# A change to a kernel

A Trainium2 kernel in raw Bass. Each change is traced through the code before it is run; then its result is given, and at the end why.

## The inputs

From the reference program:

~~~python
D_MODEL = 2048
BATCH = 1
SEQ = 256
DEPTH = 1
MIX_WIDTH = D_MODEL
FOURIER_WIDTH = MIX_WIDTH // 2
N_FOURIER_GROUPS = 4
FOURIER_GROUP_DIM = FOURIER_WIDTH // N_FOURIER_GROUPS
ATTN_WIDTH = MIX_WIDTH - FOURIER_WIDTH
HEAD_DIM = 128
N_HEADS = ATTN_WIDTH // HEAD_DIM
WINDOW_DILATIONS = ((128, 1), (512, 4), (2048, 16))
D_FF = 4 * D_MODEL
IN_WIDTH = FOURIER_WIDTH + 3 * ATTN_WIDTH
RMS_EPS = 1e-6
CTX_LEN = 256
GRID_W = 64
N_DIR = 2
MIX_WIDTH_2 = D_MODEL
GLA_HEADS = 4
GLA_WIDTH = MIX_WIDTH_2 // 2
GLA_DV = GLA_WIDTH // GLA_HEADS
GLA_DK = GLA_DV // 2
GLA_LR = 16
GLA_NORMALIZER = 16.0
MLSTM_HEADS = 4
MLSTM_WIDTH = MIX_WIDTH_2 - GLA_WIDTH
MLSTM_DV = MLSTM_WIDTH // MLSTM_HEADS
MLSTM_DK = MLSTM_DV // 2
CHUNK = 64
D_FF_2 = 128 * ((8 * D_MODEL // 3 + 127) // 128)
CONV_K = 3
EPS = 1e-6
PROJ_WIDTH = sum(PROJ_SIZES)
PROJ_SPLITS = tuple(int(s) for s in np.cumsum(PROJ_SIZES)[:-1])
_drawn_inputs = setup_inputs
def setup_inputs(seed=0):
    out = dict(first_inputs(seed))
    for name, value in second_inputs(seed + 1).items():
        if name != "x":
            out[name + "_2"] = value
    return out
def setup_inputs(seed=0):
    import zlib
    import numpy as np
    out = dict(_drawn_inputs(seed))
    spreads = {}
    factors = {'norm_mix_g': 3.703,
     'b_mod_2': 2.698,
     'gla_g_norm_2': 3.257,
     'mlstm_g_norm_2': 4.619,
     'conv_b_2': 23.508,
     'norm_mlp_g': 3.173,
     'g_norm2_2': 3.252}
    for name, (base, spread) in spreads.items():
        noise = np.random.default_rng([zlib.crc32(name.encode()), seed]).standard_normal(out[name].shape)
        drawn = base * np.exp(spread * noise) if base else spread * noise
        out[name] = __import__('jax').numpy.asarray(drawn.astype(out[name].dtype))
    for name, factor in factors.items():
        out[name] = (out[name] * factor).astype(out[name].dtype)
    return out
~~~

## The kernel

This version passes the check below. Parts that the changes do not touch are left out, as marked.

~~~python
import numpy as np
import concourse.bass as bass
from concourse import mybir
from contextlib import ExitStack
F32 = mybir.dt.float32
F32R = mybir.dt.float32r
U8 = mybir.dt.uint8
ALU = mybir.AluOpType
ACT = mybir.ActivationFunctionType
AX = mybir.AxisListType
P = 128
TOK = 256
# ... lines 13 to 24 left out
LR = 16
# ... lines 26 to 47 left out
CONST_A = [("ident", P), ("flip", P), ("suf", P), ("pre", P), ("inc_f", P), ("inc_b", P), ("one16", P),
# ... lines 49 to 56 left out
OFF_A, NA = offsets(CONST_A)
# ... lines 58 to 160 left out
def program(nc, t_in, gates_out, out):
# ... lines 162 to 164 left out
    with ctx:
# ... lines 166 to 193 left out
        K = 1024
# ... lines 195 to 197 left out
        def z_at(name, shape, dt, off, in_u=False):
            size = int(np.prod(shape[1:])) * 4
            if in_u:
                assert off + size <= 32 * K
                return at(name, shape, dt, u0 + off)
            assert Z + off + size <= 229344 - 640, (name, Z + off + size - 229344)
            return at(name, shape, dt, Z + off)
# ... lines 205 to 227 left out
        mod_slots3 = [z_at(f"mod_slot3{n}", [P, D], F32, (24 + 8 * n) * K) for n in range(2)]
        mod_slots2 = [z_at(f"mod_slot2{n}", [P, D], F32, (32 + 8 * n) * K) for n in range(2)]
        diag1 = z_at("diag1", [P, TC, P], F32, 45 * K)
        hg = z_at("hg", [P, TC, D], F32, 0, True)
        gfin1 = z_at("gfin1", [P, D], F32, 52 * K)
        gfin = z_at("gfin", [P, D], F32, 40 * K)
        junk1 = z_at("junk1", [P, 512], F32, 70 * K)
        junk2 = z_at("junk2", [P, 512], F32, 80 * K)
        junk = z_at("junk", [P, D], F32, 72 * K)
        xc = z_at("xc", [P, TC, D], F32, 32 * K)
        zc = z_at("zc", [P, TC, 4, 512], F32, 0)
        mvc = z_at("mvc", [P, TC, H, DV + 2], F32, 16 * K)
        zl = z_at("zl", [P, 10, TC, 512], F32, 0)[:, :, :, :].rearrange("p n t c -> p t n c")
        mv = z_at("mv", [P, TC, H, DV + 2], F32, 40 * K)
        LA = z_at("LA", [P, 2064], F32, 48 * K + 64)
        WK = z_at("WK", [P, 4, 512], F32, 24 * K + 64)
        KE = z_at("KE", [P, 4, 512], F32, 32 * K + 64)
        S0 = z_at("S0", [P, 2, H, DV], F32, 57 * K)
        CN = z_at("CN", [P, 2, H, 258], F32, 65 * K)
        wsr = z_at("wsr", [P, KD, 32], F32, 70 * K)
        wsh = z_at("wsh", [P, KD, 32], F32R, 74 * K)
        wsl = z_at("wsl", [P, KD, 32], F32R, 76 * K)
# ... lines 250 to 256 stand in the diff
        sm = z_at("sm", [P, TC, 32], F32, small)
        gm = z_at("gm", [P, TC, 2, 2, 8], F32, small + 256)
        wcol = z_at("wcol", [P, 2, TC, 8], F32, small + 512)
        ebend = z_at("ebend", [P, 2, H], F32, small + 640)
        mctx = z_at("mctx", [8, 4], F32, small + 704)
        kte = z_at("kte", [P, 512], F32, small + 768)
        gcol = z_at("gcol", [P, 2, 2, TC, 8], F32, small + 768 + 2048)
        hden = z_at("hden", [P, 2, TC, 4], F32, small + 1024 + 2048)
        rst = z_at("rst", [P, 4, TC, 8], F32, small + 768)
        bT = z_at("bT", [P, 2, H, TOK], F32, 0, True)
        gqT = z_at("gqT", [P, H, TOK], F32, 8 * K, True)
        gkT = z_at("gkT", [P, H, TOK], F32, 12 * K, True)
        XX = z_at("XX", [P, 2, H, TOK], F32, 16 * K, True)
        ST = z_at("ST", [P, H, TC, P], F32, 24 * K, True)
        EE = z_at("EE", [P, H, TOK], F32, 28 * K, True)
        EEs = [EE[:, :, :], zl[:, :, 0, :]]
        S1 = [z_at("S1a", [P, H, DV], F32, 0, True), z_at("S1b", [P, H, DV], F32, 52 * K)]
        kte1 = z_at("kte1", [P, 512], F32, 50 * K)
        rows = z_at("rows", [8, 11, TOK], F32, 20 * K, True)
        qI = at("qI", [P, 3, TOK], F32, whi0)
        WW = at("WW", [P, 3, 3, P], F32, whi0 + 3 * K)
        identr = at("identr", [P, P], F32R, whi0 + 3 * K + 4608)
# ... lines 279 to 291 left out
        PSA = ctx.enter_context(nc.psum_tensor("PSA", [P, 8, 512], F32))
# ... lines 293 to 304 left out
        ld = {n: sem("ld_" + n) for n in ("ident", "x0", "x1", "const", "vec", "cb", "lev", "wf", "xc", "ws", "wlr", "gf", "bl", "gh", "c", "gs", "gt", "out")}
# ... lines 306 to 318 left out
        blk2 = {n: sem(n) for n in (
            "ws_split", "nar_ready", "nar_done", "glr_ready", "glr_done", "dec_ready", "dec_done",
# ... lines 321 to 325 left out
            "w_act", "qi_done", "ms_ready", "sw_done", "mo_ready", "den_done", "mo_out", "mo_add", "ss_done", "rs_var", "rs_std", "ws_low",
            "y_done", "fin_done", "fin_act", "inv_done")}
        B = blk2
        ident = ca[:, OFF_A["ident"][0]:OFF_A["ident"][0] + P]
# ... lines 330 to 384 left out
        def _(sp):
            def load(dst, src, name):
                sp.dma_start(dst, src).then_inc(ld[name], 16)
# ... lines 388 to 446 left out
            load(ca[:, 0:P], t_in["const_a"][:, 0:P], "ident")
# ... lines 448 to 450 left out
            def store_gate(x, first):
                sp.dma_start(gates_out[x].rearrange("(k p) -> p k", p=P), modT[:, first:first + KD, 0], allow_slow_non_contiguous=True).then_inc(ld["gs"], 16)
            def load_gate(x):
                sp.wait_ge(ld["gs"], 16 * (x + 1))
                load(gtb[:, :], gates_out[x].partition_broadcast(P), "gt")
            def extra(p):
# ... lines 457 to 473 left out
                if p.name == "inC":
# ... lines 475 to 477 left out
                    load(wlr[:, :, :], t_in["w_lr"], "wlr")
# ... lines 479 to 494 left out
            for n, (t, c) in enumerate(LAST):
                sp.wait_ge(B["fin_done"] if n % 2 else B["fin_act"], n // 2 + 1)
                sp.dma_start(out[t * P:(t + 1) * P, c * 1024:(c + 1) * 1024], h[:, t, c * 1024:(c + 1) * 1024]).then_inc(ld["out"], 16)
            sp.wait_ge(ld["out"], 16 * len(LAST))
        @block.tensor
        def _(pe):
# ... lines 501 to 514 left out
                mm.then_inc(tile_used, 1)
            def mod_columns(bank, g, apart=False):
                pe.wait_ge(row_done, g + 1)
                if apart:
                    pe.wait_ge(mini_done, g)
                for c in range(2):
                    mm = pe.matmul(PSA[:, bank, UW + 2 * c:UW + 2 * c + 2], modrow[:, c * P:(c + 1) * P], cA("sel"), start=True, stop=True)
                mm.then_inc(mini_ready, 1)
            def fill_tiles(f, u, bank):
                for t in range(UNIT):
                    q = f.seq0 + UNIT * u + t
                    mod_tile(bank, q % SLOTS, 16 * (q // SLOTS + 1), t)
            def narrow(x, part):
                if part == 0:
                    pe.wait_ge(B["ws_low"], 1)
                    pe.wait_ge(u_ready, 24 + 8 * x)
                    for k in range(KD):
                        mm = product(PSA[0:32, 4, 0:TOK], wsh[:, k, :], wsl[:, k, :], uhi[:, k, :], ulo[:, k, :], k == 0, k == KD - 1)
                    mm.then_inc(B["nar_ready"], 1)
                elif part == 1:
                    pe.wait_ge(B["glr_done"], x + 1)
                    for t in range(TC):
                        mm = pe.transpose(PSA[:, 5, t * 32:(t + 1) * 32], glrT[:, t * P:(t + 1) * P], ident[0:32, 0:32])
# ... lines 538 to 547 stand in the diff
            def stream(p, u0=None, a0=None, between={}):
                def body(i, part):
                    first = isinstance(i, int) and i == 0
                    for b in range(p.blocks):
                        nblk = p.blk0 + b + i * p.blocks
                        b0 = p.bank(b)
                        new = first and b == 0
                        for t in range(p.per_block):
                            if t == 0 and not (isinstance(nblk, int) and nblk < 2):
                                pe.wait_ge(acc_free, nblk - 1)
                            if new and u0 is not None:
                                if p.kind == "tok":
                                    pe.wait_ge(u_ready, u0 + t + 1)
                            if new and a0 is not None:
                                per = 4 if p.name.startswith("dn1") else 2
                                pe.wait_ge(a_ready, a0 + (min(2 * t + 2, p.k) + per - 1) // per)
                            wh, wl = weights(p, i, b, t)
                            if p.kind == "tok":
                                xh, xl = (ahi, alo) if p.name.startswith("dn") else (uhi, ulo)
                                for kk in range(2):
                                    k = 2 * t + kk
                                    if k >= p.k:
                                        continue
# ... lines 571 to 596 left out
            def transposes(j, ns):
                banks = tp_banks(j)
                for n in ns:
# ... lines 600 to 611 left out
                    for kk in range(2):
                        for t in range(TC):
# ... lines 614 to 621 left out
                            if j in (0, 1, 4):
                                mm = pe.transpose(dst, src, ident)
# ... lines 624 to 629 left out
            pe.wait_ge(ld["ident"], 16)
            for t in range(TC):
                pe.wait_ge(ld[f"x{t}"], 16)
            transposes(0, range(4))
            stream(BY["in1"], u0=0, between=rest_of_transposes(BY["in1"], 0))
            pe.wait_ge(ld["const"], 16)
            pe.wait_ge(ld["cb"], 32)
            pe.wait_ge(ld["wf"], 16)
            pe.wait_ge(acc_free, BY["out1"].blk0)
            for s in range(NH + 3):
# ... lines 640 to 671 left out
                if s < NH:
                    if s >= 1:
                        pe.wait_ge(qk_done, s)
                    for n, c0 in enumerate((1024, 2048)):
                        for t in range(TC):
                            mm = pe.transpose(PSA[:, 4, n * TOK + t * P:n * TOK + (t + 1) * P], z1[:, t, c0 + s * DH:c0 + (s + 1) * DH], ident)
# ... lines 678 to 688 left out
                if 0 <= hd < NH:
# ... lines 690 to 692 left out
                    for kc in range(TC):
                        for t in range(TC):
                            mm = pe.transpose(PSA[:, 6, kc * TOK + t * P:kc * TOK + (t + 1) * P], lg[:, hd % 2, t, kc * P:(kc + 1) * P], ident)
# ... lines 696 to 718 left out
            def gate_matrix_rows(x, bank):
                pe.wait_ge(B["gm_done"], x + 1)
                for kind in range(2):
                    for t in range(TC):
                        dst = PSA[0:8, bank, kind * TOK + t * P:kind * TOK + (t + 1) * P]
                        pe.matmul(dst, gm[:, t, 0, kind, :], ident, start=True, stop=False)
# ... lines 725 to 745 left out
            for z in range(2):
                for t in range(TC):
                    mm = pe.transpose(PSA[:, 7, (2 * z + t) * 8:(2 * z + t + 1) * 8], rows[:, 5 + z, t * P:(t + 1) * P], ident[0:8, 0:8])
# ... lines 749 to 777 left out
            def transposed(blk, b0, done):
                for hd in range(H):
                    for t in range(TC):
                        mm = pe.transpose(PSA[:, b0 + hd // 2, (hd % 2) * TOK + t * P:(hd % 2) * TOK + (t + 1) * P],
                                          zl[:, t, blk, hd * DK:(hd + 1) * DK], ident)
# ... lines 783 to 808 left out
            for m in range(2 * LEVELS):
# ... lines 810 to 832 left out
                if m == 7:
                    pe.wait_ge(B["mr_rev"], 2)
                    pe.wait_ge(B["mt_dve"], 1)
                    for w in range(2):
                        for z in range(2):
                            for t in range(TC):
                                c = ((w * 2 + z) * TC + t) * 8
                                mm = pe.transpose(PSA[:, 0, c:c + 8], rows2[:, (5 if w == 0 else 7) + z, t * P:(t + 1) * P], ident[0:8, 0:8])
# ... lines 841 to 847 left out
            def weights_of_head(hd):
                for z in range(2):
                    e = 4 * z + hd
                    pe.matmul(PSA[:, z, 0:384], selr[0:40, e:e + 1].broadcast_to([40, P]), hl[0:40, z, 2 * z:2 * z + 3, :], start=True, stop=False)
                    diag = PSA[:, z, 0:TOK] if z else PSA[:, z, P:3 * P]
                    pe.matmul(diag, identr[:, :], maskr[z][:, :].unsqueeze(1).broadcast_to([P, 2, P]), start=False, stop=True).then_inc(B["arg_ready"], 1)
                for z in range(2):
                    e = 4 * z + hd
                    inter = hl[0:40, z, 0:2, :] if z else hl[0:40, z, 3:5, :]
                    mm = pe.matmul(PSA[:, 5, z * TOK:(z + 1) * TOK], selr[0:40, e:e + 1].broadcast_to([40, P]), inter, start=True, stop=True)
# ... lines 858 to 917 left out
        def _(act):
# ... lines 919 to 928 left out
            def evacuate(p, i, b):
# ... lines 930 to 932 left out
                if p.evac in ("z1", "zc", "zl"):
                    act.wait_ge(tile_used, end)
                    z = {"z1": z1[:, :, :].rearrange("p t (n c) -> p t n c", c=512), "zc": zc, "zl": zl}[p.evac]
                    if p.evac == "z1":
                        if not isinstance(nb, int) or nb == 0:
                            act.wait_ge(diag_done, 2)
                        for t in range(TC):
                            ins = AF(z[:, t, nb, :], PSA[:, b0 + t, :], ACT.Copy, scale=stat[:, 0, 2 + t:3 + t])
                        ins.then_inc(acc_free, 1)
                        return
                    if p.evac == "zl" and nb >= 10:
                        for t in range(TC):
                            ins = AF(mv[:, t, 2 * nb - 20:2 * nb - 18, 0:DV], PSA[:, b0 + t, :].rearrange("p (e d) -> p e d", e=2), ACT.Copy)
                        ins.then_inc(acc_free, 1)
                        return
                    if p.evac == "zc" and nb >= 4:
                        for t in range(TC):
                            ins = AF(mvc[:, t, 2 * nb - 8:2 * nb - 6, 0:DV], PSA[:, b0 + t, :].rearrange("p (e d) -> p e d", e=2), ACT.Copy)
                        ins.then_inc(acc_free, 1)
                        return
                    func = ACT.Copy if p.evac != "zl" or nb // 2 not in (1, 2) else ACT.Silu if nb // 2 == 1 else ACT.Sigmoid
# ... lines 954 to 960 left out
                if p.kind == "feat":
# ... lines 962 to 968 left out
                    AF(low, PSA[:, b0:b0 + p.main // 2, TOK:2 * TOK], ACT.Copy).then_inc(low_copied, 1)
                if p.evac == "up1":
# ... lines 971 to 976 left out
                    AF(ahi[:, :, :].rearrange("p (n f) t -> p n (f t)", f=4)[:, nb, :], sq[:, :], ACT.Copy).then_inc(a_hi, 1)
# ... lines 978 to 982 left out
            def gated_high(p, i, b):
                nb = i * p.blocks + b
                w = 2 if p.main == 8 else 1
                act.wait_ge(sv_done, nb + 1 + A0[p.name])
                if w == 2:
                    dst = ahi[:, :, :].rearrange("p (n f) t -> p n f t", f=2)[:, nb + p.dest // 2, :, :]
                else:
                    dst = ahi[:, p.dest:p.dest + 1, :]
                AF(dst, sv[:, 0:w, :], ACT.Copy).then_inc(a_hi, 1)
            def parts(p):
                return {0: evacuate, 3: gate_silu, 4: gated_high} if p.evac == "up2" else {0: evacuate}
            def at_once(p):
                for piece in parts(p).values():
                    piece(p, p.iters - 1, p.blocks - 1)
            def split(p, i, b, t):
                n = p.main_at(b, t)
                w = TW
                if p.k == 11 and t == p.per_block - 1:
                    w = NBLK
                act.wait_ge(arrived[n % SLOTS], p.plus_tiles(16 * (n // SLOTS + 1), i, 2))
                AF(whi[:, n % SLOTS, 0:w], raw[:, n % SLOTS, 0:w], ACT.Copy).then_inc(hi_done, 1)
            def mod_rows(bank, g, used):
                act.wait_ge(tile_used, used)
                if not isinstance(g, int) or g:
                    act.wait_ge(mini_ready, g)
# ... lines 1008 to 1014 stand in the diff
                    ch.link(AF(TM[:, :], LA[:, :], ACT.Abs))
                elif part == 1:
                    ch.link(AF(TM[:, :], TM[:, :], ACT.Exp, scale=-1.0))
                else:
                    AF(TM[:, :], TM[:, :], ACT.Ln, bias=1.0).then_inc(B["abs_done"], 1)
            def silu_rows():
                act.wait_ge(ld["c"], 32)
                AF(c_all[:, :], c_all[:, :], ACT.Silu)
                AF(cc_all[:, :], cc_all[:, :], ACT.Silu).then_inc(c_silu, 1)
            def c_silu_again():
                act.wait_ge(ld["c"], 48)
                AF(c_all2[:, :], c_all2[:, :], ACT.Silu).then_inc(c_silu, 1)
            def mods_all_used():
                act.wait_ge(mod_used, BY["out2"].mod0)
            def stream(p, first, between={}, early=0, rest={}):
                def body(i, part):
                    for b in range(p.blocks):
                        for t in range(p.per_block):
                            if isinstance(i, int) and i == 0 and b == 0 and t == 0 and -1 in first:
                                first[-1]()
                            if not (isinstance(i, int) and i == 0 and b == 0 and t < early):
                                split(p, i, b, t)
# ... lines 1037 to 1066 left out
            def deviation(s):
# ... lines 1068 to 1071 left out
                AF(stat[:, s, 2:4], stat[:, s, 0:2], ACT.Sqrt, scale=1.0 / D, bias=cst[:, 63:64]).then_inc(stdd, 1)
            def sum_squares(s, src):
                for t in range(TC):
                    if src is h:
                        act.wait_ge(ld[f"x{t}"], 16)
# ... lines 1077 to 1080 left out
            def transposes_hi(j, A, Bc, ns=range(8)):
                banks = tp_banks(j)
                for n in ns:
                    act.wait_ge(tp_ready, 8 * j + n + 1)
                    if A is None:
                        ins = AF(uhi[:, 2 * n:2 * n + 2, :], PSA[:, banks[n], :], ACT.Copy)
                    else:
                        for kk in range(2):
                            k = 2 * n + kk
                            ins = AF(uhi[:, k, :], PSA[:, banks[n], kk * TOK:(kk + 1) * TOK], ACT.Identity,
                                     scale=A[:, k:k + 1], bias=Bc[:, k:k + 1] if Bc is not None else 0.0)
# ... lines 1092 to 1094 left out
            def start():
                act.wait_ge(ld["vec"], 16)
                AF(cst[:, 0:2 * KD].rearrange("p (k w) -> p w k", w=2),
                   vec[:, OFF_V["c"][0]:OFF_V["c"][0] + 2 * KD].rearrange("p (w k) -> p w k", w=2), ACT.Silu).then_inc(silu_done, 1)
            def mix1():
                for s in range(NH + 3):
                    g = s // 2
                    if s % 2 == 0 and g < NG:
# ... lines 1103 to 1105 left out
                        AF(AB[:, g % 2, 0, :], PSA[:, 0, 0:TOK], ACT.Copy).then_inc(fa_act, 1)
                    if s % 2 == 1 and g < NG:
# ... lines 1108 to 1111 left out
                        AF(nv[:, :, :], halves[:, :, EVEN:TOK], ACT.Copy)
                        AF(re[:, :, 0:EVEN:P], halves[:, :, 0:EVEN:P], ACT.Copy).then_inc(fb_act, 1)
                    g = s // 2 - 1
                    if s % 2 == 0 and 0 <= g < NG:
                        act.wait_ge(fc_ready, g + 1)
                        AF(uhi[:, 2 * g:2 * g + 2, :], PSA[:, 3, :], ACT.Copy).then_inc(fc_hi, 1)
                    if s < NH:
# ... lines 1119 to 1121 left out
                        AF(qk[:, s % 2, :], PSA[:, 4, :], ACT.Copy).then_inc(qk_done, 1)
# ... lines 1123 to 1129 left out
                    if 0 <= hd < NH:
# ... lines 1131 to 1133 left out
                        AF(pT[:, hd % 2, :, :], PSA[:, 6, :], ACT.Copy).then_inc(pt_done, 1)
                    hd = s - 3
                    if 0 <= hd < NH:
                        act.wait_ge(o_ready, hd + 1)
                        AF(uhi[:, 8 + hd, :], PSA[:, 7, 0:TOK], ACT.Copy).then_inc(o_hi, 1)
# ... lines 1139 to 1145 left out
            def narrow_split():
                act.wait_ge(ld["ws"], 16)
                AF(wsh[:, :, :], wsr[:, :, :], ACT.Copy).then_inc(B["ws_split"], 1)
            def context_states():
# ... lines 1150 to 1154 left out
                for n in range(4):
                    act.wait_ge(B["st_ready"], n + 1)
                    AF(S0[:, n // 2, 2 * (n % 2):2 * (n % 2) + 2, :], PSA[:, n, :], ACT.Copy).then_inc(B["st_done"], 1)
                for n in range(8):
                    act.wait_ge(B["cn_ready"], n + 1)
                    AF(CN[:, n // 4, n % 4, :], PSA[:, 4 + n % 2, 0:DV + 2], ACT.Copy).then_inc(B["cn_done"], 1)
            def heads2():
                heads = BY["heads"]
                def decays(m):
# ... lines 1164 to 1168 left out
                    AF(k_, k_, ACT.Exp, scale=-1.0).then_inc(B["e_exp"], 1)
# ... lines 1170 to 1183 left out
                def masks():
                    AF(hl[:, :, :, :].rearrange("p z h c -> p (z h c)"), ident[0:40, 0:1].broadcast_to([40, 10 * P]), ACT.Copy, scale=0.0).then_inc(B["hl_zero"], 1)
                    AF(identr[:, :], ident, ACT.Copy)
                    AF(selr[0:32, :], ident[0:32, 0:8], ACT.Copy)
                    AF(selr[32:64, :], ident[32:64, 32:40], ACT.Copy)
                    for z in range(2):
                        ins = AF(maskr[z][:, :], cA("inc_b" if z else "inc_f"), ACT.Copy, scale=-16.0 * NEG, bias=NEG)
                    ins.then_inc(B["mask_done"], 1)
                def row_highs():
                    act.wait_ge(B["mr_exp"], 2)
                    act.wait_ge(B["hl_zero"], 1)
                    AF(hl[0:8, 0, 1:5, :].rearrange("p (r h) c -> p r (h c)", h=2), rows2[:, 9:11, :], ACT.Copy)
                    AF(hl[0:8, 0, 0, :], rows2[:, 9, P:TOK], ACT.Copy).then_inc(B["hl_hi"], 1)
                    AF(hl[0:8, 1, 0:2, :].rearrange("p h c -> p (h c)"), rows2[:, 10, ::-1], ACT.Copy)
                    AF(hl[0:8, 1, 2:4, :].rearrange("p h c -> p (h c)"), rows2[:, 9, ::-1], ACT.Copy)
                    AF(hl[0:8, 1, 4, :], rows2[:, 9, TOK - 1:P - 1:-1], ACT.Copy).then_inc(B["hl_hi"], 1)
# ... lines 1200 to 1210 left out
                def forward_output(hd):
                    act.wait_ge(B["den_done"], hd + 1)
                    for jc in range(TC):
                        ins = AF(zl[:, jc, (1 if hd < 2 else 7), (hd % 2) * DV:(hd % 2 + 1) * DV], PSA[:, 2 + jc, 0:DV], ACT.Copy, scale=hden[:, 0, jc, 1:2])
# ... lines 1215 to 1220 left out
                AF(bT[:, 0, :, :], PSA[:, 6:8, :], ACT.Copy).then_inc(B["cum_done"], 1)
                act.wait_ge(B["gqt_ready"], 1)
                AF(gqT[:, :, :], PSA[:, 0:2, :], ACT.Copy, scale=DK ** -0.5).then_inc(B["gqt_act"], 1)
                decays(0)
                act.wait_ge(B["cum_ready"], 2)
                AF(bT[:, 1, :, :], PSA[:, 4:6, :], ACT.Copy).then_inc(B["cum_done"], 1)
                for m in range(2 * LEVELS - 1):
# ... lines 1228 to 1237 left out
                    if m == 4:
                        act.wait_ge(B["mt_ready"], 1)
                        AF(mqT[:, :, :], PSA[:, 0:2, :], ACT.Copy).then_inc(B["mt_act"], 1)
                    if m == 6:
                        act.wait_ge(B["w_arg"], 2)
                        AF(rows2[:, 7, :], rows2[:, 8, :], ACT.Exp, scale=-1.0)
# ... lines 1244 to 1250 left out
                for n in range(4):
                    act.wait_ge(B["go_ready"], n + 1)
                    AF(zl[:, n // 2, 6 * (n % 2), :], PSA[:, (2 if n // 2 else 6) + n % 2, :], ACT.Copy).then_inc(B["go_done"], 1)
# ... lines 1254 to 1273 left out
                act.wait_ge(ld["gh"], 16)
# ... lines 1275 to 1278 left out
                act.wait_ge(B["int_ready"], H)
                transposes_hi(4, gains, None, (2, 3))
                split(p, 0, 0, 2)
                split(p, 0, 0, 3)
                head_squares(3)
                deviations(2)
                act.wait_ge(B["mo_ready"], 2 * H)
                split(p, 0, 0, 4)
                transposes_hi(4, gains, None, (4, 5))
                split(p, 0, 0, 5)
                transposes_hi(4, gains, None, (6, 7))
            interlude = {"in1": mix1, "inC": context_states, "inL": heads2, "out2": norm_2}
            def context_squares():
                act.wait_ge(ld["xc"], 32)
                act.wait_ge(a_ready, 4 * GROUPS1)
                sum_squares(2, xc)
            ctx_norm = {(1, 0): context_squares, (1, 3): narrow_split}
            for n in range(4):
                ctx_norm[1, 4 + n] = lambda n=n: transposes_hi(2, colA[:, 2, :], shift(0, 1), (2 * n, 2 * n + 1))
            def latent_squares(nb):
                if nb == 0:
                    act.wait_ge(h_final, 2)
                for t in range(TC):
# ... lines 1302 to 1307 stand in the diff
                sum_squares(0, h)
            between = {"in1": {(0, 7): mix_squares}, "dn1_3": ctx_norm, "inC": lat_norm}
            start()
            before, over = None, {}
            for p in STREAMS:
                rest, over = over, {}
                if before is not None and before.evac == "up2":
                    for d, piece in parts(before).items():
                        last = lambda piece=piece, q=before: piece(q, q.iters - 1, q.blocks - 1)
                        if d and p.per_block * p.blocks > p.lead + 3:
                            rest[divmod(p.lead - 1 + d, p.per_block)] = last
                        elif d > 1:
                            over[0, d - 2] = last
                def flush(q=before, inline=not (rest or over), early_tail=bool(over)):
                    if inline:
                        at_once(q)
                    else:
                        parts(q)[0](q, q.iters - 1, q.blocks - 1)
                        if early_tail and 1 in parts(q):
                            parts(q)[1](q, q.iters - 1, q.blocks - 1)
                    if q.name in interlude:
                        interlude[q.name]()
                if p.name == "in1":
# ... lines 1331 to 1351 left out
            for t, c in LAST[0::2]:
                AF(h[:, t, c * 1024:(c + 1) * 1024], hg[:, t, c * 1024:(c + 1) * 1024], ACT.Copy, scale=stat[:, 6, 2 + t:3 + t]).then_inc(B["fin_act"], 1)
        @block.vector
        def _(dve):
            ch = Chain(dve, dve_step)
            def mod_adds(bank, g):
# ... lines 1358 to 1360 left out
                TT(modT[:, :, :].rearrange("p (n c) w -> p n c w", c=2)[:, g, :, :],
                   PSA[:, bank, UW:UW + 4].rearrange("p (c w) -> p c w", w=2), bm.unsqueeze(2).broadcast_to([P, 2, 2]),
                   ALU.add).then_inc(mini_done, 1)
            TT, TS, STT, CP = dve.tensor_tensor, dve.tensor_scalar, dve.scalar_tensor_tensor, dve.tensor_copy
            def evacuate(p, i, b):
# ... lines 1366 to 1380 left out
                if p.evac == "gres":
                    dve.wait_ge(tile_used, end)
                    hb = h[:, :, :].rearrange("p t (n c) -> p t n c", c=512)[:, :, nb, :]
                    if nb == 0 or not isinstance(nb, int):
                        dve.wait_ge(ld["gt"], 16 if p.name == "out2" else 32)
# ... lines 1386 to 1394 left out
                    if p.name == "dn2_2":
                        dve.wait_ge(acc_free, p.blk0 + nb + 1)
                        dve.wait_ge(h_part, PARTED.index(p.name) * 4 + nb + 1)
                        if nb == 0:
                            dve.wait_ge(ld["gf"], 32)
                        cols = slice(nb * NBLK, (nb + 1) * NBLK)
                        TT(hg[:, :, cols], h[:, :, cols], gfin[:, cols].unsqueeze(1).broadcast_to([P, TC, NBLK]), ALU.mult).then_inc(evac_step, 1)
# ... lines 1402 to 1440 left out
            def gated_low(p, i, b):
# ... lines 1442 to 1450 left out
                TT(dl, sv[:, 0:w, :], dh, ALU.subtract).then_inc(a_ready, 1)
# ... lines 1452 to 1461 left out
            def evacuate_low(p, i, b):
# ... lines 1463 to 1465 left out
                TT(alo[:, :, :].rearrange(f4, f=4)[:, nb, :], sq[:, :], ahi[:, :, :].rearrange(f4, f=4)[:, nb, :],
                   ALU.subtract).then_inc(a_ready, 1)
            def split(p, i, b, t):
                n = p.main_at(b, t)
                w = TW
                if p.k == 11 and t == p.per_block - 1:
                    w = NBLK
                dve.wait_ge(hi_done, p.main0 + b * p.per_block + t + 1 + i * p.per_iter)
                TT(wlo[:, n % SLOTS, 0:w], raw[:, n % SLOTS, 0:w], whi[:, n % SLOTS, 0:w], ALU.subtract).then_inc(lo_done, 1)
            def mod_sum(p, i, b, j, who, vectors):
                m = p.mod_no(b, j)
                slot = {"inC": mod_slots3, "inL": mod_slots2}.get(p.name, mod_slots)[m % 2]
                col = p.mod_col(i, b, j)
                last = who == vectors - 1
                if who == 0:
                    dve.wait_ge(mod_here[m % 2], p.counted(16 * (m // 2 + 1), i, 8 * p.mods_per_iter))
                    dve.wait_ge(c_silu, 2 if p.name == "inL" else 1)
                    if m:
                        dve.wait_ge(mod_used, p.counted(m, i, p.mods_per_iter))
                else:
                    dve.wait_ge(mod_half, p.mod_col(i, b, j) + 1)
                by = cc_all if who else c_all2 if p.name == "inL" else c_all
                ins = STT(slot[:, :] if last else mod_junk[:, :], slot[:, :], 1.0, by[:, :], ALU.mult, ALU.mult, accum_out=modT[:, col, who:who + 1])
                ins.then_inc(mod_used if last else mod_half, 1)
            def add_biases(upto, lo, hi, who):
                dve.wait_ge(mod_used, upto)
# ... lines 1492 to 1498 stand in the diff
                ch.link(dve.memset(gm[:, :, :, :, :], 0.0))
                for z in range(2):
                    c = 16 + 8 * z
                    TT(gm[:, :, z, 0, 4 * z:4 * z + 4], sm[:, :, c:c + 4], bgate[:, 8 * z:8 * z + 4].unsqueeze(1).broadcast_to([P, TC, 4]), ALU.add)
                    TT(LAf[:, :, z, :], sm[:, :, c + 4:c + 8], bgate[:, 8 * z + 4:8 * z + 8].unsqueeze(1).broadcast_to([P, TC, 4]), ALU.add)
            def gates_mid(x):
                dve.wait_ge(ld["bl"], 16)
                dve.wait_ge(B["dec_ready"], x + 1)
                for t in range(TC):
                    ins = TT(LA[:, t * 1024:(t + 1) * 1024], PSA[:, 4 + 2 * t:6 + 2 * t, :], blr[:, :, :], ALU.add)
                ins.then_inc(B["dec_done"], 1)
            def gates_end(x):
                dve.wait_ge(B["abs_done"], x + 1)
                STT(LA[:, :], LA[:, :], 0.0, TM[:, :], ALU.min, ALU.subtract).then_inc(B["gate_done"], 1)
                dve.wait_ge(B["gate_done"], x + 1)
                for z in range(2):
                    ins = CP(gm[:, :, z, 1, 4 * z:4 * z + 4], LAf[:, :, z, :])
                ins.then_inc(B["gm_done"], 1)
            def stream(p, first, between={}, early=0, rest={}):
                def body(i, part):
                    for b in range(p.blocks):
                        for t in range(p.per_block):
# ... lines 1521 to 1548 left out
            def masks_as_bytes():
                dve.wait_ge(ld["lev"], 16)
                ch.link(CP(levels[:, :], lev_in[:, :]))
            def summed(s):
                c = list(SUMMED.values()).index(s)
                dve.wait_ge(sq_part, 8 * (c + 1))
                dve.tensor_reduce(stat[:, s, 0:2], part[:, :, :], axis=AX.X, op=ALU.add).then_inc(varr, 1)
# ... lines 1556 to 1558 left out
            def diagonals(s, where):
                for t in range(TC):
                    TS(where[:, t, :], ident, stat[:, s, 2 + t:3 + t], None, ALU.mult).then_inc(diag_done, 1)
            def transposes_lo(j, A, Bc, ns=range(8)):
# ... lines 1563 to 1571 left out
                for n in ns:
# ... lines 1573 to 1575 left out
                    if A is None:
                        TT(ulo[:, 2 * n:2 * n + 2, :], PSA[:, banks[n], :], uhi[:, 2 * n:2 * n + 2, :], ALU.subtract).then_inc(u_ready, 1)
                        continue
                    for kk in range(2):
# ... lines 1580 to 1582 left out
                        ins = STT(dst, PSA[:, banks[n], cols], A[:, k:k + 1], uhi[:, k, :], ALU.mult, ALU.subtract)
# ... lines 1584 to 1591 left out
            def modulated(n, scale, who, g):
                m = modT[:, scale * KD:(scale + 1) * KD, who]
# ... lines 1594 to 1600 left out
            def mix1():
                dve.wait_ge(ld["const"], 16)
                dve.wait_ge(ld["cb"], 32)
                for s in range(NH + 3):
# ... lines 1605 to 1612 left out
                    if s % 2 == 1 and g < NG:
# ... lines 1614 to 1616 left out
                        TT(re[:, :, TOK - 1:P:-1], inner, nv[:, :, :], ALU.subtract).then_inc(fb_done, 1)
                    g = s // 2 - 1
                    if s % 2 == 0 and 0 <= g < NG:
                        dve.wait_ge(fc_hi, g + 1)
                        TT(ulo[:, 2 * g:2 * g + 2, :], PSA[:, 3, :], uhi[:, 2 * g:2 * g + 2, :], ALU.subtract).then_inc(fc_lo, 1)
# ... lines 1622 to 1637 left out
                    if 0 <= hd < NH:
                        dve.wait_ge(o_hi, hd + 1)
                        TT(ulo[:, 8 + hd, :], PSA[:, 7, 0:TOK], uhi[:, 8 + hd, :], ALU.subtract).then_inc(o_lo, 1)
                    if 6 <= s < 10:
                        split(BY["out1"], 0, 0, s - 6)
            def final(s, after, ts=range(TC)):
                dve.wait_ge(ld["gf"], 16)
                for t in ts:
                    STT(h[:, t, :], h[:, t, :], stat[:, s, 2 + t:3 + t], gfin1[:, :], ALU.mult, ALU.mult).then_inc(after, 1)
            def narrow_split():
                dve.wait_ge(B["ws_split"], 1)
                TT(wsl[:, :, :], wsr[:, :, :], wsh[:, :, :], ALU.subtract).then_inc(B["ws_low"], 1)
            def norm_mlp():
                transposes_lo(1, v_("g_mlp"), None)
            def mlp_scale():
                summed(1)
# ... lines 1654 to 1661 left out
            def context_states():
# ... lines 1663 to 1678 left out
                for n in range(4):
                    z, t = n // 2, n % 2
                    TT(WK[:, n, :].rearrange("p (e k) -> p e k", e=H), zc[:, t, 1, :].rearrange("p (e k) -> p e k", e=H),
                       wcol[:, z, t, 4 * z:4 * z + 4].unsqueeze(2).broadcast_to([P, H, DK]), ALU.mult).then_inc(B["wk_done"], 1)
            def heads2():
                heads = BY["heads"]
                STf = ST[:, :, :, :].rearrange("p e t j -> p (e t) j")
                def from_mid(m):
# ... lines 1687 to 1697 left out
                    TT(out_, b_, at_mid.broadcast_to(list(out_.shape)), ALU.subtract).then_inc(B["e_sub"], 1)
# ... lines 1699 to 1708 left out
                def take(m):
# ... lines 1710 to 1717 left out
                    mask = mask.unsqueeze(1).broadcast_to([P, 8, P // (2 * L), L])
# ... lines 1719 to 1735 left out
                def row_chain(part):
                    if part == 0:
                        gate_rows_sum(1, rows2, 0)
                    elif part == 1:
                        ch.link(TT(rows2[:, 5, :], rows2[:, 0, :], rows2[:, 2, :], ALU.subtract))
# ... lines 1741 to 1751 left out
                def row_lows():
                    dve.wait_ge(B["hl_hi"], 2)
                    TT(hl[32:40, 0, 1:5, :].rearrange("p (r h) c -> p r (h c)", h=2), rows2[:, 9:11, :],
                       hl[0:8, 0, 1:5, :].rearrange("p (r h) c -> p r (h c)", h=2), ALU.subtract)
                    TT(hl[32:40, 0, 0, :], rows2[:, 9, P:TOK], hl[0:8, 0, 0, :], ALU.subtract).then_inc(B["hl_lo"], 1)
                    TT(hl[32:40, 1, 0:2, :].rearrange("p h c -> p (h c)"), rows2[:, 10, ::-1], hl[0:8, 1, 0:2, :].rearrange("p h c -> p (h c)"), ALU.subtract)
                    TT(hl[32:40, 1, 2:4, :].rearrange("p h c -> p (h c)"), rows2[:, 9, ::-1], hl[0:8, 1, 2:4, :].rearrange("p h c -> p (h c)"), ALU.subtract)
                    TT(hl[32:40, 1, 4, :], rows2[:, 9, TOK - 1:P - 1:-1], hl[0:8, 1, 4, :], ALU.subtract).then_inc(B["hl_lo"], 1)
# ... lines 1760 to 1774 left out
                diag = ident.unsqueeze(1).broadcast_to([P, 8, P])
# ... lines 1776 to 1846 left out
                dve.wait_ge(ld["gh"], 16)
# ... lines 1848 to 1860 left out
                transposes_lo(4, gains, None, (4, 5))
                first_split(5)
                transposes_lo(4, gains, None, (6, 7))
            def first_split(t):
                split(BY["out2"], 0, 0, t)
            def out2():
                dve.wait_ge(mini_done, BY["out2"].unit0)
                modulated(5, 4, 0, "g_n2")
                summed(5)
                inverse_rms(5)
                diagonals(5, diag0)
                transposes_lo(5, colA[:, 5, :], shift(3, 0))
            interlude = {"in1": mix1, "inC": context_states, "inL": heads2, "out2": out2}
            def context_diagonals():
                add_biases(BY["inC"].mod0, 0, FOR_BOTH, 2)
                add_biases(BY["inC"].mod0, FOR_BOTH, FOR_BOTH + FOR_MLP, 1)
                modulated(2, 1, 1, "g_n1")
                inverse_rms(2)
                diagonals(2, diag0)
            def latent_diagonals():
                modulated(3, 1, 0, "g_n1")
                inverse_rms(4)
# ... lines 1883 to 1889 stand in the diff
            between = {"in1": {(1, 1): mix_inverse}, "dn1_3": ctx_norm, "inC": lat_norm}
            for n in range(4):
                ctx_norm[1, 4 + n] = lambda n=n: transposes_lo(2, colA[:, 2, :], shift(0, 1), (2 * n, 2 * n + 1))
            start()
            before, over = None, {}
            for p in STREAMS:
                rest, over = over, {}
                if before is not None and before.evac in ("up1", "up2"):
                    for d, piece in parts(before).items():
                        last = lambda piece=piece, q=before: piece(q, q.iters - 1, q.blocks - 1)
                        if d and p.per_block * p.blocks > p.lead + 3:
                            rest[divmod(p.lead - 1 + d, p.per_block)] = last
                        elif d > 1:
                            over[0, d - 2] = last
                def flush(q=before, inline=not (rest or over), early_tail=bool(over)):
                    if inline:
                        at_once(q)
                    else:
                        parts(q)[0](q, q.iters - 1, q.blocks - 1)
                        if early_tail and 1 in parts(q):
                            parts(q)[1](q, q.iters - 1, q.blocks - 1)
                    if q.name in interlude:
# ... lines 1912 to 1916 left out
                elif p.name == "inC":
                    first = {p.lead - 1: flush, p.lead: lambda: (summed(3), inverse_rms(3)), p.lead + 1: lambda: final(3, h_final, (0,)),
# ... lines 1919 to 1931 left out
            summed(6)
# ... lines 1933 to 1937 left out
def constants():
    s = np.arange(P)
    t = np.arange(TOK)
    a = {"ident": np.eye(P), "flip": np.eye(P)[::-1], "suf": (s[:, None] > s[None, :]) / 16.0, "pre": (s[:, None] < s[None, :]) / 16.0,
# ... lines 1942 to 1944 left out
    const_a = np.concatenate([a[n] for n, _ in CONST_A], axis=1).astype(np.float32)
# ... lines 1946 to 1951 left out
    b = {"dft_half": chunks(np.concatenate([cos[:, :EVEN], sin[:, 1:P]], axis=1)), "dft_cos": chunks(cos), "dft_nsin": chunks(-sin),
         "dist": chunks(d), "logcount": chunks(logcount)}
    const_b = np.concatenate([b[n] for n, _ in CONST_B], axis=1).astype(np.float32)
# ... lines 1955 to 1962 left out
    levels = np.concatenate(lv, axis=1).astype(np.float32)
# ... lines 1964 to 1971 left out
    k, n = w.shape
    return np.ascontiguousarray(w.reshape(2, 8, P, n // P, P).transpose(3, 0, 2, 1, 4)).reshape(-1, P, TW)
def columns(v):
    return np.asarray(v).reshape(-1, P).T
def layout(x, norm_mix_g, w_in, w_fourier, w_out, norm_mlp_g, w_up, w_down, norm_final_g, c_2, ctx_2, c_ctx_2, w_mod_2, b_mod_2,
           g_norm1_2, g_norm2_2, w_in_2, gla_w_lr_2, gla_b_lr_2, mlstm_b_gate_2, gla_g_norm_2, mlstm_g_norm_2, w_out_2, w_up_2,
           conv_w_2, conv_b_2, w_down_2, g_final_2):
    t = dict(constants())
    t["x"], t["ctx"] = np.asarray(x)[0], np.asarray(ctx_2)[0]
    t["w_in"] = token_tiles(np.asarray(w_in)[0])
    t["w_out"] = token_tiles(np.asarray(w_out)[0])
    t["w_up"] = feature_tiles(np.asarray(w_up)[0])
    t["w_down"] = np.concatenate([token_tiles(np.asarray(w_down)[0, q * 2048:(q + 1) * 2048]) for q in range(GROUPS1)])
    t["w_fourier"] = np.asarray(w_fourier)[0].reshape(NG, 2, P, 256).transpose(2, 0, 1, 3)
    w = np.asarray(w_mod_2)[0]
    t["w_mod_rows"] = np.ascontiguousarray(w[:, 0:UNIT_COL * P].T).reshape(UNIT_COL, P, D)
    t["w_mod"] = unit_tiles(w[:, UNIT_COL * P:])
    t["c_rows"] = np.stack([np.asarray(c_2).reshape(-1), np.asarray(c_ctx_2).reshape(-1)])
    w = np.asarray(w_in_2)[0]
    at, part = 0, {}
    for name, n in (("gq", 512), ("gk", 512), ("gv", 1024), ("gg", 1024), ("lr", 16), ("mq", 512), ("mk", 512), ("mv", 1024),
                    ("mo", 1024), ("mg", 16)):
        part[name] = w[:, at:at + n]
# ... lines 1995 to 2001 stand in the diff
    t["w_out2"] = token_tiles(np.asarray(w_out_2)[0])
    w = np.asarray(w_up_2)[0].reshape(D, 2, F2, P).transpose(0, 2, 1, 3).reshape(D, 2 * DFF2)
    t["w_up2"] = feature_tiles(w)
    w = np.asarray(w_down_2)[0]
    t["w_down2"] = np.concatenate([token_tiles(w[g * 2048:(g + 1) * 2048]) for g in range(2)])
    t["w_down2b"] = w[4096:].reshape(GROUP2[2], P, 4, NBLK).transpose(2, 1, 0, 3).reshape(4, P, GROUP2[2] * NBLK)
    t["g_final1"], t["g_final2"] = np.asarray(norm_final_g), np.asarray(g_final_2)
    conv = np.asarray(conv_w_2)[0].reshape(9, F2, P).transpose(2, 1, 0).reshape(P, F2 * 9)
    vec = {"g_mix": columns(norm_mix_g), "g_mlp": columns(norm_mlp_g), "g_n1": columns(g_norm1_2), "g_n2": columns(g_norm2_2),
           "c": columns(c_2), "cc": columns(c_ctx_2), "b_mod": columns(b_mod_2), "conv_w": conv, "conv_b": columns(conv_b_2)}
    t["vec"] = np.concatenate([vec[n] for n, _ in VEC], axis=1)
    return {n: np.ascontiguousarray(a) for n, a in t.items()}
def build(nc, arrays):
    t_in = {n: nc.dram_tensor("in_" + n, a.shape, mybir.dt.from_np(a.dtype), kind="ExternalInput").ap() for n, a in arrays.items()}
    out = nc.dram_tensor("out_0", (TOK, D), F32, kind="ExternalOutput").ap()
    gates_out = nc.dram_tensor("gate_rows", (2, D), F32, kind="Internal").ap()
    program(nc, t_in, gates_out, out)
def kernel(**inputs):
    import concourse.bacc as bacc
    from concourse.bass_utils import run_bass_kernel_spmd
    arrays = layout(**inputs)
    nc = bacc.Bacc("TRN2", target_bir_lowering=False, num_devices=1)
    build(nc, arrays)
    r = run_bass_kernel_spmd(nc, [{"in_" + n: a for n, a in arrays.items()}], core_ids=[0])
    return np.asarray(r.results[0]["out_0"]).reshape(1, TOK, D)
~~~

## The check

Each version is built for the chip and then run in the instruction-level simulator with its race detector on. The run must end, and the outputs must be finite and agree with the reference within bounds. A version can fail by a data race, a semaphore race, a deadlock, NaN or inf, wrong values, a read of memory that it has not written, or a refusal by the build. The simulator fills memory that was never written with NaN and refuses most reads of bytes that still belong to an earlier tile.

## Change 1, to the kernel above

~~~diff
--- before.py
+++ after.py
@@ -250,7 +250,10 @@
         blr = z_at("blr", [P, 2, 512], F32, 78 * K)
         TM = z_at("TM", [P, 2064], F32, 22 * K)
         glrT = z_at("glrT", [32, TOK], F32, 39 * K)
-        wlr = z_at("wlr", [LR, 2, 512], F32, 40 * K + 64)
+        wlr = z_at("wlr", [80, 2, 512], F32, 40 * K + 64)
+        wl3 = z_at("wl3", [80, 2, 512], F32R, 40 * K + 64)
+        wl_high = z_at("wl_high", [80, 2, 512], F32R, 48 * K)
+        lr3 = z_at("lr3", [80, TOK], F32R, 46 * K)
         qB = z_at("qB", [P, 2, H, TOK], F32, 74 * K)
         gtb = z_at("gtb", [P, D], F32, 74 * K)
         small = 82 * K
@@ -538,10 +541,10 @@
                     mm.then_inc(B["glr_ready"], 1)
                 else:
                     pe.wait_ge(B["nar_done"], x + 1)
-                    pe.wait_ge(ld["wlr"], 16)
+                    pe.wait_ge(B["ws_low"], 2)
                     for t in range(TC):
                         for z in range(2):
-                            mm = pe.matmul(PSA[:, 4 + 2 * t + z, :], glrT[0:LR, t * P:(t + 1) * P], wlr[:, z, :], start=True, stop=True)
+                            mm = pe.matmul(PSA[:, 4 + 2 * t + z, :], lr3[0:80, t * P:(t + 1) * P], wl3[0:80, z, :], start=True, stop=True)
                     mm.then_inc(B["dec_ready"], 1)
             def narrow_parts(x):
                 return {(0, 4): lambda: narrow(x, 0), (0, 6): lambda: narrow(x, 1), (1, 1): lambda: narrow(x, 2)}
@@ -1008,7 +1011,14 @@
                 AF(modrow[:, :], PSA[:, bank, 0:UW], ACT.Copy).then_inc(row_done, 1)
             def low_rank(x):
                 act.wait_ge(B["nar_ready"], x + 1)
+                AF(lr3[0:LR, :], PSA[0:LR, 4, 0:TOK], ACT.Copy)
+                AF(lr3[64:64 + LR, :], PSA[0:LR, 4, 0:TOK], ACT.Copy)
                 AF(glrT[:, :], PSA[0:32, 4, 0:TOK], ACT.Copy).then_inc(B["glr_done"], 1)
+            def low_rank_weights():
+                act.wait_ge(ld["wlr"], 16)
+                AF(lr3[0:80, :], ident[0:80, 0:1].broadcast_to([80, TOK]), ACT.Copy, scale=0.0)
+                AF(wl_high[64:80, :, :], wlr[64:80, :, :], ACT.Copy)
+                AF(wl3[0:64, :, :], wlr[0:64, :, :], ACT.Copy).then_inc(B["ws_split"], 1)
             def gates(x, part):
                 if part == 0:
                     act.wait_ge(B["dec_done"], x + 1)
@@ -1302,6 +1312,7 @@
                     part_square("lat", nb, t)
             lat_norm = {(1, nb): lambda nb=nb: latent_squares(nb) for nb in range(4)}
             lat_norm[1, 4] = lambda: deviation(4)
+            lat_norm[0, 5] = low_rank_weights
             def mix_squares():
                 act.wait_ge(c_done, 1)
                 root_table(0)
@@ -1492,7 +1503,12 @@
                 bm = v_("b_mod")[:, lo:hi].unsqueeze(2).broadcast_to([P, hi - lo, who])
                 ch.link(TT(modT[:, lo:hi, 0:who], modT[:, lo:hi, 0:who], bm, ALU.add))
             LAf = LA[:, 2048:2064].rearrange("p (t z h) -> p t z h", t=TC, z=2)
+            def low_rank_weights():
+                dve.wait_ge(B["ws_split"], 2)
+                TT(wl3[64:80, :, :], wlr[64:80, :, :], wl_high[64:80, :, :], ALU.subtract).then_inc(B["ws_low"], 1)
             def gates(x):
+                dve.wait_ge(B["glr_done"], x + 1)
+                TT(lr3[32:32 + LR, :], glrT[0:LR, :], lr3[0:LR, :], ALU.subtract)
                 dve.wait_ge(B["glr_ready"], x + 1)
                 CP(sm[:, :, :], PSA[:, 5, 0:64]).then_inc(B["nar_done"], 1)
                 dve.wait_ge(B["nar_done"], x + 1)
@@ -1883,7 +1899,7 @@
                 dve.wait_ge(tp_ready, 24)
                 diagonals(4, diag1)
             ctx_norm = {(1, 1): context_diagonals, (1, 3): narrow_split}
-            lat_norm = {(1, 3): lambda: summed(4), (1, 5): latent_diagonals}
+            lat_norm = {(0, 6): low_rank_weights, (1, 3): lambda: summed(4), (1, 5): latent_diagonals}
             def mix_inverse():
                 dve.wait_ge(stdd, 1)
                 dve.reciprocal(stat[:, 0, 2:4], stat[:, 0, 2:4]).then_inc(diag_done, 2)
@@ -1995,7 +2011,8 @@
         at += n
     t["w_in2"] = token_tiles(np.concatenate([part[n] for n in ("gq", "mq", "gg", "mo", "gk", "mk", "gv", "mv")], axis=1))
     t["w_in2_narrow"] = np.concatenate([part["lr"], part["mg"]], axis=1).reshape(KD, P, 32).transpose(1, 0, 2)
-    t["w_lr"] = np.asarray(gla_w_lr_2)[0].transpose(1, 0, 2)
+    w = np.asarray(gla_w_lr_2)[0].transpose(1, 0, 2)
+    t["w_lr"] = np.concatenate([w, 0 * w, w, 0 * w, w])
     t["b_lr"] = np.asarray(gla_b_lr_2)[0]
     t["b_gate"] = np.asarray(mlstm_b_gate_2)[0].reshape(16)
     t["g_heads"] = columns(np.concatenate([np.tile(np.asarray(gla_g_norm_2)[0], H), np.tile(np.asarray(mlstm_g_norm_2)[0], H)]))
~~~

### Trace

1. Hunks.
 - `wlr` grows from 16 to 80 partitions. New are `wl3` (same bytes, F32R), `wl_high` (48K) and `lr3` (46K, [80,256]).
 - PE part 2 waits `ws_low` >= 2 instead of `ld["wlr"]`, and multiplies `lr3[0:80]` by `wl3[0:80]` into banks 4 to 7.
 - ACT `low_rank` gains two writes of `lr3`. The new ACT `low_rank_weights` zeroes `lr3`, fills `wl_high` and `wl3[0:64]`, and increments `ws_split`.
 - ACT `lat_norm[0, 5]` holds it.
 - DVE gets `low_rank_weights` (increments `ws_low`), and `gates` writes `lr3[32:48]`.
 - DVE `lat_norm` gets (0, 6).
 - `layout` stacks w, 0, w, 0, w.

2. Is the product right? Five blocks of 16 rows give 80. Rows 0-15 are high(lr) times high(w), rows 32-47 are low(lr) times high(w), and rows 64-79 are high(lr) times `wlr - wl_high`. Rows 16-31 and 48-63 hold zero weights, and `lr3` there is zeroed by `AF(lr3[0:80, :], ..., scale=0.0)`. This is the usual three-term split, without low times low. The values are right if the zeroing comes first.

3. Bytes. `wlr` and `wl3` take 41024..45120, `lr3` 47104..48128, and `wl_high` 49152..53248. `glrT` takes 39936..40960 and `diag1` 46080..47104, so `lr3` starts exactly where `diag1` ends. `mod_slots3` ends at 40960. `LA` starts at 49216 and overlaps `wl_high`.

4. Can `LA` overwrite `wl_high` too early? `gates_mid` waits `dec_ready`. PE gives that after `ws_low` >= 2, which follows DVE's read of `wl_high`. The gate columns `LAf` start at 49216 + 8192 = 57408, past 53248. This closes.

5. `xc` covers 32768..49152, under `wlr` and `lr3`. ACT writes `lr3` only after `ld["wlr"]`. The waits in front of that load are left out. The load already overwrote bytes of `xc`, so `lr3` likely inherits whatever order that load has. Other users of 48K in the left-out lines cannot be judged.

6. Second use, x=1. ACT overwrites `lr3[0:16]` and `lr3[64:80]` after `nar_ready` >= 2. PE raises it behind the x=0 decay matmuls, and the Trainium skill's TensorE page says that matmuls complete in program order. DVE's x=0 read precedes `nar_done`, which PE waited for. DVE's own rewrite waits `glr_done` >= 2. `mod_slots2[1]` at 40960..49152 covers `wl3` and `lr3`; its load waits are left out. It already covered `wlr`, read by the very matmul that now reads `lr3`. `mv` also lies there, but it is written from block 10.

7. Semaphores. `ws_split` gets 1 from `narrow_split` and 2 from the new function, both on ACT. `ws_low` gets 1 and 2, both on DVE. The waits are 1 and 2 in the same order. PE's dropped wait on `ld["wlr"]` is covered: `ws_low` 2 follows `ws_split` 2, which follows that load. DVE at (0, 6) needs ACT at (0, 5), which needs the load. No printed cycle appears, though how these dictionaries merge with the narrow pieces on ACT and DVE is left out.

8. Operands. `lr3[64:80]` starts at partition 64, `lr3[32:48]` at 32, and `wl_high[64:80]` at 64. DVE's two inputs start in the same quadrant each time: 0 and 0, or 64 and 64. One matmul output is 512 fp32, one bank. `wl3` in place over `wlr` is element on element. PSUM is read by ACT only. The two DVE subtractions touch only SBUF.

9. RAW for PE. Rows 32-47 are written by DVE before `CP(sm...)`, which raises `nar_done`. Rows 0-15 and 64-79 are written before `glr_done`, which DVE waits for. `wl3[0:64]` precedes `ws_split` 2, and `wl3[64:80]` carries `ws_low`. All of these close.

10. What separates the zeroing of `lr3` from `low_rank`'s first write of it? Both are ACT writes of the same bytes: rows 0-15 and 64-79. `low_rank(0)` waits only `nar_ready` >= 1. PE raises that in part 0 at (0, 4), after `ws_low` >= 1 and `u_ready` >= 24. Neither depends on the zeroing, which ACT issues at (0, 5). The zeroing carries no increment. The `ws_split` increment behind it is waited for by DVE only, and comes back to PE as `ws_low` 2 in part 2, after `low_rank(0)` must already have finished.

11. Could a split in between order them? `split` waits `arrived[n % SLOTS]`, which belongs to an older occupant's release of the slot. The loads for tiles 6 or 7 need no ACT work issued after (0, 5) unless the ring is very short. The value of `SLOTS` and the key of `low_rank` are left out, so this cannot be settled fully, but no printed line gives the order.

12. Does a same-engine overwrite need a wait? The code handles this shape explicitly elsewhere. `hl` is zeroed with `.then_inc(B["hl_zero"], 1)`, and ACT itself waits `B["hl_zero"]` before `AF(hl[0:8, ...])`. On DVE, `ch.link(dve.memset(gm...))` comes before the writes into `gm`. The bass page's rule says that same-engine waits are often required because the pipelines are deep. The Trainium skill's ScalarE page says that back-to-back ACTIVATEs overlap by about 93 ns, so issue order is not completion order. The new zeroing is the only such printed pair without its wait.

13. A further hazard: if the left-out key of `low_rank(0)` came before (0, 5), the zeroing would erase valid rows. That too would be a fault, but the line is not visible.

14. Weighing. Arithmetic, space, operand legality and semaphore counts close on the printed lines. What remains is the unordered pair of ACT writes on `lr3` rows 0-15 and 64-79. It would be met first, in the inC stream, as a data race. The uncertainty is whether a write after a write on one engine counts for the detector, and whether a left-out wait orders the pair. The forecast is a data race, with a pass still quite possible.

Verdict before the run: it fails with a data race (chance of passing: 46 in 100).

### Result

The version failed with a data race.

~~~text
RaceCondition: Single-core race (core 0)
WRITE(lr3_120) without proper synchronization with prior op WRITE(lr3_120) which is Activation instruction #572, but this WRITE is only synchronized with Activation instructions through #569.
Prior Instruction I-14585 : ACT Activation wait:S[ld_wlr]>=16 out=[dt.float32r@lr3_120_set:[[256, 80], [1, 256]]] in=[dt.float32@ca_54_set:[[900, 80], [0, 256]], 0, 0, 0] func=ActivationFunctionType.Copy 
Current Instruction I-14591 : ACT Activation wait:S[nar_ready]>=1 out=[dt.float32r@lr3_120_set:[[256, 16], [1, 256]]] in=[dt.float32@PSA_set+2048:[[4096, 16], [1, 256]], 0, 1, 0] func=ActivationFunctionType.Copy 
~~~

## Trying a fix

Step 10 found this: Prior I-14585, ACT #572, is the `lr3[0:80]` zeroing; Current I-14591 is `low_rank(0)`'s write of 16 partitions, waiting only `nar_ready` >= 1 and synchronized through #569. ACT needs its own `ws_split` >= 2, whose increment follows the zeroing; this covers the `lr3[64:80]` write too.

~~~diff
--- before.py
+++ after.py
@@ -1011,4 +1011,5 @@
                 AF(modrow[:, :], PSA[:, bank, 0:UW], ACT.Copy).then_inc(row_done, 1)
             def low_rank(x):
+                act.wait_ge(B["ws_split"], 2)
                 act.wait_ge(B["nar_ready"], x + 1)
                 AF(lr3[0:LR, :], PSA[0:LR, 4, 0:TOK], ACT.Copy)
~~~

The second `ws_split` increment sits on the last ACT write of `low_rank_weights`, so waiting for 2 orders the zeroing before both `lr3` writes. The message shows that group issued before `low_rank(0)`, so ACT cannot block on its own later work, and for x=1 the count already stands. No bytes or counts change. The remaining risk is a hidden clash of `wl_high` or `lr3` with loads or writes in left-out lines. A pass is likely. Chance of passing: 83 in 100.

The patched version passed the check.

The run confirms that ordering the zeroing before `low_rank`'s writes clears the race and that no second fault shows in the check; the patched version was not run on a chip. The patch cures the fault: ACT now waits for an increment behind the zeroing. It gives up only the freedom to start `low_rank(0)` before the `wl3` copy completes; for x=1 the count already stands.

## Why change 1 failed

The deciding rule for ACT: a same-engine write over a write needs an explicit drain in between or a wait that covers the first write, on its own increment or on that of a later compute instruction of that engine, directly or through waits on another engine whose chain passes through such an increment. Before the change ACT's `low_rank` wrote only `glrT`, with no clear in front of it, so `nar_ready` was enough.

On a chip the order very likely holds anyway (not run). The Trainium skill's ScalarE page lets neighbouring ACTIVATEs overlap by only about 93 ns, its PSUM page calls the queue strict FIFO, and three ACTIVATEs of 1024 elements per partition stand between the writes.

The trace in hindsight. The forecast was right, and for the reported pair. Step 10 decided it. Step 12 is false in "so issue order is not completion order": the 93 ns is for back-to-back ACTIVATEs, and here the copies into `wl_high` and `wl3`, 1024 elements each and about 1.04 µs by the page's formula, lie between. Step 8's "PSUM is read by ACT only" holds for the added lines alone: DVE reads `PSA` in `CP(sm[:, :, :], PSA[:, 5, 0:64])` and in `gates_mid`. The byte sums of steps 3 to 6 recount correctly. The result settles step 11, since no left-out wait orders the pair, and step 13, since the zeroing is issued before `low_rank`. The patched version settles, for the checker, the doubts of steps 5 to 7. Steps 3, 5, 6, 7, 11 and 13 rested partly on left-out lines.

To carry over. When a write, such as a one-time clear, is added to bytes that the same engine (other than PE) later overwrites, find before the later write an explicit drain of that engine, or a wait whose increment sits on the first write or on a compute instruction of that engine after it; waits on another engine count only if their chain passes through such an increment.
